# A change to a kernel

A Trainium2 kernel in Tile. Each change is traced through the code before it is run; then its result is given, and at the end why.

## The inputs

From the reference program:

~~~python
D_MODEL = 1024
BATCH = 1
SEQ = 1024
DEPTH = 1
N_MIXERS = 4
RMS_EPS = 1e-6
N_MOD = 6
SB_HEADS = 16
SB_HEAD_DIM = D_MODEL // SB_HEADS
SB_QBLOCK = 128
GLA_HEADS = 4
GLA_DK = D_MODEL // (2 * GLA_HEADS)
GLA_DV = D_MODEL // GLA_HEADS
GLA_GATE_RANK = 16
GLA_GATE_TAU = 16.0
GLA_CHUNK = 64
GLA_IN = 2 * GLA_HEADS * GLA_DK + 2 * GLA_HEADS * GLA_DV + GLA_GATE_RANK
CONV_WIDTH = 3
DIL_PATTERNS = ((128, 1), (512, 4), (2048, 16))
DIL_GROUPS = len(DIL_PATTERNS)
DIL_HEADS = 8
DIL_HEAD_DIM = 64
DIL_QBLOCK = 128
MOE_GROUPS = 4
MOE_PER_GROUP = 8
MOE_EXPERTS = MOE_GROUPS * MOE_PER_GROUP
MOE_TOPK = 2
MOE_D_FF = D_MODEL // 2
MOE_BLOCK = 128
N_SB = (DEPTH + 3) // N_MIXERS
N_GLA = (DEPTH + 2) // N_MIXERS
N_CONV = (DEPTH + 1) // N_MIXERS
N_DIL = DEPTH // N_MIXERS
kernel_name = "hybrid_sb_gla_conv_dilated_hmoe"
_drawn_inputs = setup_inputs
def setup_inputs(seed: int = 0) -> dict:
    key = jax.random.key(seed)
    keys = jax.random.split(key, 26)
    D = D_MODEL
    def nrm(i, shape, scale):
        return jax.random.normal(keys[i], shape, jnp.float32) * scale
    sb_w = SB_HEADS * SB_HEAD_DIM
    gla_dqk = GLA_HEADS * GLA_DK
    gla_dv = GLA_HEADS * GLA_DV
    dil_w = DIL_HEADS * DIL_HEAD_DIM
    return {
        "x": nrm(0, (BATCH, SEQ, D), 1.0),
        "c": nrm(1, (BATCH, D), 1.0),
        "ada_w": nrm(2, (DEPTH, D, N_MOD * D), 0.5 * D ** -0.5),
        "ada_b": nrm(3, (DEPTH, N_MOD * D), 0.01),
        "norm_g": 1.0 + nrm(4, (DEPTH, 2, D), 0.02),
        "final_g": 1.0 + nrm(5, (D,), 0.02),
        "sb_w_in": nrm(6, (N_SB, D, 3 * sb_w), D ** -0.5),
        "sb_w_out": nrm(7, (N_SB, sb_w, D), sb_w ** -0.5),
        "gla_w_in": nrm(8, (N_GLA, D, GLA_IN), D ** -0.5),
        "gla_w_gate_up": nrm(9, (N_GLA, GLA_GATE_RANK, gla_dqk), GLA_GATE_RANK ** -0.5),
        "gla_b_gate": nrm(10, (N_GLA, gla_dqk), 0.01),
        "gla_norm_g": 1.0 + nrm(11, (N_GLA, GLA_DV), 0.02),
        "gla_w_out": nrm(12, (N_GLA, gla_dv, D), gla_dv ** -0.5),
        "conv_w_in": nrm(13, (N_CONV, D, 3 * D), D ** -0.5),
        "conv_w": nrm(14, (N_CONV, CONV_WIDTH, D), CONV_WIDTH ** -0.5),
        "conv_b": nrm(15, (N_CONV, D), 0.01),
        "conv_w_out": nrm(16, (N_CONV, D, D), D ** -0.5),
        "dil_w_in": nrm(17, (N_DIL, D, DIL_GROUPS * 3 * dil_w), D ** -0.5),
        "dil_w_out": nrm(18, (N_DIL, dil_w, D), dil_w ** -0.5),
        "moe_w_grp": nrm(19, (DEPTH, D, MOE_GROUPS), D ** -0.5),
        "moe_b_grp": nrm(20, (DEPTH, MOE_GROUPS), 0.01),
        "moe_w_exp": nrm(21, (DEPTH, D, MOE_EXPERTS), D ** -0.5),
        "moe_b_exp": nrm(22, (DEPTH, MOE_EXPERTS), 0.01),
        "moe_w_gate": nrm(23, (DEPTH, MOE_EXPERTS, D, MOE_D_FF), D ** -0.5),
        "moe_w_up": nrm(24, (DEPTH, MOE_EXPERTS, D, MOE_D_FF), D ** -0.5),
        "moe_w_down": nrm(25, (DEPTH, MOE_EXPERTS, MOE_D_FF, D), MOE_D_FF ** -0.5),
    }
def setup_inputs(seed=0):
    import zlib
    import numpy as np
    out = dict(_drawn_inputs(seed))
    spreads = {}
    factors = {'ada_b': 4.209, 'norm_g': 5.038, 'final_g': 2.696, 'moe_b_grp': 8.0, 'moe_b_exp': 8.0}
    for name, (base, spread) in spreads.items():
        noise = np.random.default_rng([zlib.crc32(name.encode()), seed]).standard_normal(out[name].shape)
        drawn = base * np.exp(spread * noise) if base else spread * noise
        out[name] = __import__('jax').numpy.asarray(drawn.astype(out[name].dtype))
    for name, factor in factors.items():
        out[name] = (out[name] * factor).astype(out[name].dtype)
    return out
~~~

## The kernel

This version passes the check below. Parts that the changes do not touch are left out, as marked.

~~~python
import collections
import functools
import itertools
from contextlib import ExitStack
import concourse.bass as bass
import concourse.tile as tile
from concourse import mybir
from concourse.masks import make_identity
from concourse._compat import with_exitstack
F32 = mybir.dt.float32
F32R = mybir.dt.float32r
BF16 = mybir.dt.bfloat16
I32 = mybir.dt.int32
U32 = mybir.dt.uint32
AF = mybir.ActivationFunctionType
ALU = mybir.AluOpType
PSUM = bass.MemoryType.PSUM
DRAM = bass.MemoryType.DRAM
P = 128
D = 1024
T = 1024
NT = T // P
ND = D // P
H = 16
NP = H // 2
E = 32
FF = 512
NF = FF // P
EPS = 1e-6
NBLK = 46
RO = 6
LFIRST = 14
RM = 4
SLEAD = 2
BGLAG = 4
BG0, BG1, BGP, BGD = 64, 8, 4, 1
HT1 = 10
NADA = 6
AD0, AD1 = 3, 2
WQAT = (-3, 1)
WOAT = 84
OOB = 1 << 20
NEG = -1e30
def dap(ap, offset, pattern):
    return bass.AP(tensor=ap.tensor, offset=ap.offset + offset, ap=pattern)
@with_exitstack
def decoder_layer(ctx, tc, x, c, ada_w, ada_b, norm_g, final_g, w_in, w_out, w_grp, b_grp,
                  w_exp, b_exp, w_gate, w_up, w_down, out, dbg=None):
    nc = tc.nc
    AX = mybir.AxisListType.X
    ctx.enter_context(tc.manual_schedule())
    const = ctx.enter_context(tc.tile_pool(name="const", bufs=1))
    big = ctx.enter_context(tc.tile_pool(name="big", bufs=1))
    dram = ctx.enter_context(tc.tile_pool(name="dram", bufs=1, space=DRAM))
    ps = ctx.enter_context(tc.tile_pool(name="ps", bufs=1, space=PSUM))
    sm = ctx.enter_context(tc.tile_pool(name="sm", bufs=1))
    actx = ExitStack()
    sma = actx.enter_context(tc.tile_pool(name="sma", bufs=1))
    cnt = [0]
    turn = {}
    free_b = collections.deque((big, f"b{i}") for i in range(NBLK))
    free_m = collections.deque((ps, f"m{i}") for i in range(4))
    free_z = collections.deque((ps, f"z{i}") for i in range(2))
    held = {}
    def take(slots, shape, dt, nm):
        cnt[0] += 1
        if not slots:
            raise RuntimeError(f"no slot for {nm}: " + str(collections.Counter(v[3] for v in held.values() if v[1] is slots)))
        pool, tag = slots.popleft()
        t = pool.tile(list(shape), dt, tag=tag, name=f"{nm}{cnt[0]}")
        held[id(t)] = (t, slots, (pool, tag), nm)
        return t
    def free(*tiles):
        for t in tiles:
            _, slots, tag, _ = held.pop(id(t))
            slots.append(tag)
    def blk(shape=(P, 1024), dt=F32, nm="b"):
        return take(free_b, shape, dt, nm)
    def pm(shape=(P, 512), nm="pm"):
        return take(free_m, shape, F32, nm)
    def pz(nm="z"):
        return take(free_z, [P, 2, 512], F32, nm)
    def small(shape, dt=F32, nm="s", bufs=2, pool=sm):
        cnt[0] += 1
        k = turn[nm] = turn.get(nm, -1) + 1
        return pool.tile(list(shape), dt, tag=f"{nm}_{k % bufs}", name=f"{nm}{cnt[0]}", bufs=1)
    def mm3(pt, lh, ll, rh, rl, start, stop):
        nc.tensor.matmul(pt, lh, rh, start=start, stop=False)
        nc.tensor.matmul(pt, lh, rl, start=False, stop=False)
        nc.tensor.matmul(pt, ll, rh, start=False, stop=stop)
    def split(raw, hi_eng="s", lo_eng="v", keep=False):
        shape = list(raw.shape)
        hi, lo = blk(shape, F32R, nm="hi"), blk(shape, F32R, nm="lo")
        if hi_eng == "s":
            nc.scalar.copy(hi, raw)
        else:
            nc.vector.tensor_copy(hi, raw)
        (nc.vector if lo_eng == "v" else nc.gpsimd).tensor_tensor(lo, raw, hi, op=ALU.subtract)
        if not keep:
            free(raw)
        return hi, lo
    ident = const.tile([P, P], F32, name="ident")
    make_identity(nc, ident)
    ones = const.tile([P, 1], F32, name="ones")
    nc.vector.memset(ones, 1.0)
    epsc = const.tile([P, 1], F32, name="epsc")
    nc.vector.memset(epsc, EPS)
    mhalf = const.tile([P, 1], F32, name="mhalf")
    nc.vector.memset(mhalf, -0.5)
    o_d = dram.tile([D, T], F32, name="o_d")
    mod_d = dram.tile([1, 4096], F32, name="mod_d")
    h2_d = dram.tile([T, D], F32, name="h2_d")
    x1_d = dram.tile([T, D], F32, name="x1_d")
    y2_d = dram.tile([2 * T, D], F32, name="y2_d")
    rows = blk((72, P), nm="rows")
    nc.scalar.dma_start(rows[64:72, :], dap(c, 0, [[P, ND], [1, P]]))
    nc.scalar.dma_start(rows[0:48, :], dap(ada_b, 0, [[P, 48], [1, P]]))
    nc.scalar.dma_start(rows[48:64, :], dap(norm_g, 0, [[P, 16], [1, P]]))
    def rms_stats(xt):
        junk = blk(nm="junk")
        ss = small([P, 1], nm="ss")
        nc.scalar.activation(junk, xt, AF.Square, accum_out=ss)
        free(junk)
        ms = small([P, 1], nm="ms")
        nc.vector.tensor_scalar(ms, ss, 1.0 / D, EPS, op0=ALU.mult, op1=ALU.add)
        rstd = small([P, 1], nm="rstd", bufs=8)
        nc.gpsimd.tensor_tensor(rstd, ms, mhalf, op=ALU.pow)
        return rstd
    xh = {}
    def load_xh(half):
        for t in range(half * 4, half * 4 + 4):
            xh[t] = blk(nm="x")
            nc.sync.dma_start(xh[t], x[0, t * P:(t + 1) * P, :])
    def norm_x(half):
        ts = range(half * 4, half * 4 + 4)
        rst = [rms_stats(xh[t]) for t in ts]
        for t, r in zip(ts, rst):
            nc.scalar.activation(xh[t], xh[t], AF.Copy, scale=r)
    def load_v(cc):
        raws = []
        for j in range(2):
            r = blk((P, 4, 256), nm="wv")
            nc.sync.dma_start(r, dap(w_in, 4 * j * P * 3072 + 2048 + cc * 256,
                                     [[3072, P], [P * 3072, 4], [1, 256]]))
            raws.append(r)
        return raws
    def load_qk(hp, which):
        r = blk((P, ND, P), nm="wq")
        nc.sync.dma_start(r, dap(w_in, which * 1024 + hp * P, [[3072, P], [P * 3072, ND], [1, P]]))
        return r
    load_xh(0)
    wv_raw = load_v(0)
    pt = pm()
    nc.tensor.transpose(pt[:, :72], rows, ident[:72, :72])
    cols = const.tile([P, 72], F32, name="cols")
    nc.scalar.copy(cols, pt[:, :72])
    free(pt, rows)
    csig = const.tile([P, ND], F32, name="csig")
    nc.scalar.activation(csig, cols[:, 64:72], AF.Sigmoid)
    nc.vector.tensor_tensor(csig, csig, cols[:, 64:72], op=ALU.mult)
    bias_c = cols[:, 0:48]
    ng_c = cols[:, 48:64]
    norm_x(0)
    wv0 = [split(r, lo_eng="g", keep=True) for r in wv_raw]
    hTh = [blk(dt=F32R, nm="hTh") for _ in range(ND)]
    hTl = [blk(dt=F32R, nm="hTl") for _ in range(ND)]
    htp = {}
    def ht_transpose(half, d, pt=None):
        own = pt is None
        if own:
            pt = pm()
        for j in range(4):
            nc.tensor.transpose(pt[:, j * P:(j + 1) * P], xh[half * 4 + j][:, d * P:(d + 1) * P], ident)
        htp[half, d] = (pt, own)
    TT = {}
    def ht_evac(half, d):
        pt, own = htp.pop((half, d))
        sl = slice(half * 512, half * 512 + 512)
        if d % 2 == 0:
            TT[half, d // 2] = blk((P, 2, 512), nm="tt")
        tt = TT[half, d // 2][:, d % 2, :]
        nc.scalar.activation(hTh[d][:, sl], pt, AF.Copy, scale=s1c[:, d:d + 1])
        if d in (2, 4, 6):
            nc.scalar.activation(tt, pt, AF.Copy, scale=s1c[:, d:d + 1])
        else:
            nc.vector.tensor_scalar(tt, pt, s1c[:, d:d + 1], None, op0=ALU.mult)
        if own:
            free(pt)
        (nc.gpsimd if d in (1, 3, 5) else nc.vector).tensor_tensor(hTl[d][:, sl], tt, hTh[d][:, sl], op=ALU.subtract)
        if d == ND - 1:
            free(*[xh.pop(half * 4 + j) for j in range(4)])
    def ht_shift(half, d):
        sl = slice(half * 512, half * 512 + 512)
        tt = TT[half, d // 2][:, d % 2, :]
        nc.scalar.activation(hTh[d][:, sl], tt, AF.Identity, bias=sh1c[:, d:d + 1])
        nc.vector.scalar_tensor_tensor(hTl[d][:, sl], tt, sh1c[:, d:d + 1], hTh[d][:, sl],
                                       op0=ALU.add, op1=ALU.subtract)
        if d % 2:
            free(TT.pop((half, d // 2)))
    zt = [pz(), pz()]
    for d in range(7):
        ht_transpose(0, d, zt[d // 2][:, d % 2, :] if d < 4 else None)
    mod1 = const.tile([P, 16], F32, name="mod1")
    s1c = const.tile([P, ND], F32, name="s1c")
    sh1c = mod1[:, 0:8]
    ADA = {}
    def ada_load(s, k):
        ADA[s, k] = a = blk(nm="ada")
        nc.sync.dma_start(a, dap(ada_w, k * P * 6144 + s * 1024, [[6144, P], [1, 1024]]))
    def ada_sum(s, k):
        a = ADA.pop((s, k))
        if k == 0:
            ADA[s] = blk(nm="acc")
            nc.vector.tensor_scalar(ADA[s], a, csig[:, 0:1], None, op0=ALU.mult)
        else:
            nc.vector.scalar_tensor_tensor(ADA[s], a, csig[:, k:k + 1], ADA[s], op0=ALU.mult, op1=ALU.add)
        free(a)
    def ada_cols(s):
        acc = ADA.pop(s)
        pt = pm()
        for m in range(8):
            nc.tensor.matmul(pt[:, m:m + 1], acc[:, m * P:(m + 1) * P], ones, start=True, stop=True)
        free(acc)
        cs = slice(8 * s, 8 * s + 8)
        nc.vector.tensor_tensor(mod1[:, cs], pt[:, 0:8], bias_c[:, cs], op=ALU.add)
        free(pt)
    for k in range(ND):
        ada_load(1, k)
        ada_sum(1, k)
    ada_cols(1)
    nc.vector.scalar_tensor_tensor(s1c, mod1[:, 8:16], 1.0, ng_c[:, 0:8], op0=ALU.add, op1=ALU.mult)
    load_xh(1)
    for k in range(NADA):
        ada_load(0, k)
    for d in range(ND):
        ht_evac(0, d)
        if d == 1:
            ht_transpose(0, ND - 1, zt[0][:, 0, :])
    free(*zt)
    norm_x(1)
    def v_shift():
        acc, onesm = blk((P, 256), nm="va"), blk((P, P), nm="on")
        nc.gpsimd.memset(onesm, 1.0)
        for k in range(ND):
            w = wv_raw[k // 4][:, k % 4, :]
            if k == 0:
                nc.vector.tensor_scalar(acc, w, sh1c[:, 0:1], None, op0=ALU.mult)
            else:
                nc.vector.scalar_tensor_tensor(acc, w, sh1c[:, k:k + 1], acc, op0=ALU.mult, op1=ALU.add)
        free(*wv_raw)
        pt = pm()
        nc.tensor.matmul(pt[:, 0:256], onesm, acc, start=True, stop=True)
        free(acc, onesm)
        for v in VP[0]:
            nc.vector.tensor_tensor(v, v, pt[:, None, 0:256].to_broadcast([P, 4, 256]), op=ALU.add)
        free(pt)
    VP = {}
    def v_tile(cc, t):
        if t % 4 == 0:
            VP.setdefault(cc, []).append(blk((P, 4, 256), nm="v"))
        pt = pm()
        ts = slice(t * P, (t + 1) * P)
        for d in range(ND):
            h, l = WV[cc][d // 4]
            mm3(pt[:, 0:256], hTh[d][:, ts], hTl[d][:, ts], h[:, d % 4, :], l[:, d % 4, :],
                d == 0, d == ND - 1)
            if d % 2 and d < ND - 1:
                yield
        nc.vector.tensor_copy(VP[cc][t // 4][:, t % 4, :], pt[:, 0:256])
        free(pt)
        if t == NT - 1:
            for w in WV.pop(cc):
                free(*w)
        yield
    def vproj(cc):
        return itertools.chain(*[v_tile(cc, t) for t in range(NT)])
    QK = {}
    def qk_half(hp, which, half):
        if half == 0:
            QK.setdefault(hp, []).extend(blk(dt=F32R, nm="qk") for _ in range(2))
        hi, lo = QK[hp][2 * which:2 * which + 2]
        wh, wl = WQ[hp, which]
        sl = slice(half * 512, half * 512 + 512)
        pt = pm()
        for d in range(ND):
            mm3(pt, wh[:, d, :], wl[:, d, :], hTh[d][:, sl], hTl[d][:, sl], d == 0, d == ND - 1)
            if d < ND - 1:
                yield
        nc.scalar.copy(hi[:, sl], pt)
        nc.vector.tensor_tensor(lo[:, sl], pt, hi[:, sl], op=ALU.subtract)
        free(pt)
        if half == 1:
            free(*WQ.pop((hp, which)))
        yield
    def proj(hp):
        return itertools.chain(*[qk_half(hp, which, half) for which in range(2) for half in range(2)])
    acc2 = {}
    rowq = []
    wait = [0]
    def ada2():
        todo = [(q, j) for q in range(8) for j in range(4)]
        raws = {}
        def load(n):
            if n < len(todo):
                q, j = todo[n]
                raws[n] = a = blk((P, 2, 512), nm="ad2")
                nc.sync.dma_start(a, dap(ada_w, 2 * j * P * 6144 + 2048 + q * 512,
                                         [[6144, P], [P * 6144, 2], [1, 512]]))
        for n in range(BGD):
            load(n)
        for n, (q, j) in enumerate(todo):
            load(n + BGD)
            if q % 2 == 0 and j == 0:
                acc2[q // 2] = blk((P, 2, 512), nm="acc2")
            ac = acc2[q // 2][:, q % 2, :]
            a = raws.pop(n)
            for k in (2 * j, 2 * j + 1):
                if k == 0:
                    nc.vector.tensor_scalar(ac, a[:, 0, :], csig[:, 0:1], None, op0=ALU.mult)
                else:
                    nc.vector.scalar_tensor_tensor(ac, a[:, k % 2, :], csig[:, k:k + 1], ac,
                                                   op0=ALU.mult, op1=ALU.add)
            free(a)
            if j == 3:
                rowq.append(q)
            yield
    def ada2_row(q):
        pt = pm()
        nc.tensor.matmul(pt[0:1, :], ones, acc2[q // 2][:, q % 2, :], start=True, stop=True)
        mr = blk((1, 512), nm="mr")
        nc.sync.dma_start(mr, dap(ada_b, 2048 + q * 512, [[512, 1], [1, 512]]))
        nc.vector.tensor_tensor(mr, pt[0:1, :], mr, op=ALU.add)
        free(pt)
        nc.gpsimd.dma_start(mod_d[0:1, q * 512:(q + 1) * 512], mr)
        free(mr)
        if q % 2:
            free(acc2.pop(q // 2))
    def bg_step():
        advance(bg, 1)
        if rowq:
            wait[0] += 1
            if wait[0] >= BGLAG:
                wait[0] = 0
                ada2_row(rowq.pop(0))
    def advance(g, n):
        for _ in range(n):
            if next(g, "end") == "end":
                return
    def run_all(g):
        for _ in g:
            pass
    AU = {}
    AT = {}
    carry = {}
    def s_unit(hp, i, cch):
        qh, ql, kh, kl = QK[hp]
        n = min(512, (i + 1) * P - cch * 512)
        diag = cch == i // 4
        z = pz()
        qs = slice(i * P, (i + 1) * P)
        ks = slice(cch * 512, cch * 512 + n)
        for n_, (a, b) in enumerate(((qh, kh), (qh, kl), (ql, kh))):
            for h in range(2):
                hs = slice(64 * h, 64 * h + 64)
                nc.tensor.matmul(z[:, h, :n], a[hs, qs], b[hs, ks], start=n_ == 0, stop=n_ == 2)
        p = blk((P, 2, 512), nm="p")
        s = small([P, 2, 513], nm="S", bufs=3, pool=sma)
        nc.scalar.activation(s[:, :, :n], z[:, :, :n], AF.Sigmoid, scale=-0.125)
        nc.scalar.activation(p[:, :, :n], z[:, :, :n], AF.Sigmoid, scale=0.125)
        if diag:
            for t, f in ((s, 1.0), (p, 0.0)):
                nc.gpsimd.affine_select(t[:, :, n - P:n], t[:, :, n - P:n], pattern=[[0, 2], [-1, P]],
                                        compare_op=ALU.is_gt, fill=f, base=0, channel_multiplier=1)
            nc.gpsimd.memset(s[:, :, n:n + 1], 1.0)
        else:
            CP[hp, i, cch] = carry[hp]
        free(z)
        SU.append((hp, i, cch, p, s, n))
        carry[hp] = s
    SU = []
    CP = {}
    def s_scan():
        if not SU:
            return
        hp, i, cch, p, s, n = SU.pop(0)
        if (hp, i, cch) in CP:
            nc.vector.tensor_copy(s[:, :, n:n + 1], CP.pop((hp, i, cch))[:, :, 0:1])
        for h in range(2):
            r = s[:, h, 0:n][:, ::-1]
            nc.vector.tensor_tensor_scan(r, r, r, s[:, h, n:n + 1], op0=ALU.mult, op1=ALU.bypass)
        nc.vector.tensor_tensor(p[:, :, :n], p[:, :, :n], s[:, :, 1:n + 1], op=ALU.mult)
        AU[hp, i, cch] = p
    def t_micro(hp, i):
# ... lines 394 to 398 left out
        def one(p, h, cch, nj):
            pt = pm((P, 4, P))
            for j in range(nj):
                nc.tensor.transpose(pt[:, j, :], p[:, h, j * P:(j + 1) * P], ident)
            nc.scalar.copy(at[h][cch][:, 0:nj, qo:qo + P], pt[:, 0:nj, :])
            free(pt)
            if h == 1:
                free(p)
        ops = []
        for cch in range(i // 4 + 1):
            p = AU.pop((hp, i, cch))
            for h in range(2):
                ops.append(functools.partial(one, p, h, cch, min(4, i + 1 - cch * 4)))
        return ops
    def av_micro(hp, g):
        vt = VP[hp // 2]
        vo = (hp % 2) * P
        nj = 2 * g + 2
        box = []
        def one(j0):
            at = AT[hp, g]
            if j0 == 0:
                box.append(pm())
            pa = box[0]
            for j in (j0, j0 + 1):
                q0 = P if j == nj - 1 else 0
                for h in range(2):
                    nc.tensor.matmul(pa[64 * h:64 * h + 64, q0:256],
                                     vt[j // 4][:, j % 4, vo + 64 * h:vo + 64 * h + 64],
                                     at[h][j // 4][:, j % 4, q0:256], start=j == 0, stop=j == nj - 1)
# ... lines 429 to 440 left out
    NU = len(units)
    pend = []
    def due(n_):
        ops = []
        for item in [q for q in pend if q[0] <= n_]:
            pend.remove(item)
            ops += item[1](*item[2:])
        return ops
    def weave(ops, fill, nf):
        advance(fill, nf)
        for op in ops:
            op()
# ... lines 453 to 459 left out
    WQ, WV, LQ, LV = {}, {0: wv0}, {}, {}
    def weights(n_):
        for d, at, fn in ((2, wq_at, lambda k: LQ.__setitem__(k, load_qk(*k))),
                          (0, wq_at, lambda k: WQ.__setitem__(k, split(LQ.pop(k)))),
                          (2, wv_at, lambda k: LV.__setitem__(k, load_v(k))),
                          (0, wv_at, lambda k: WV.__setitem__(k, [split(r) for r in LV.pop(k)]))):
            k = at.get(n_ + d)
            if k is not None:
                fn(k)
    wo_raw, wo = {}, []
    def load_wo(d):
        if d < ND:
            wo_raw[d] = r = blk(nm="wor")
            nc.sync.dma_start(r, w_out[0, d * P:(d + 1) * P, :])
    def load_o(t):
        r = blk((P, ND, P), nm="or")
        nc.sync.dma_start(r, o_d[:, t * P:(t + 1) * P].rearrange("(d p) q -> p d q", p=P))
        return r
    def mod_row(i, nm):
        b = blk(nm=nm)
        nc.sync.dma_start(b, mod_d[0:1, i * 1024:(i + 1) * 1024].to_broadcast([P, 1024]))
        return b
    def load_x(t):
        xt = blk(nm="xr")
        nc.sync.dma_start(xt, x[0, t * P:(t + 1) * P, :])
        return xt
    OR, XR, OT, ROW = {}, {}, {}, {}
    wr = const.tile([P, ND, 40], F32, name="wr")
# ... lines 488 to 490 left out
    br = const.tile([P, 40], F32, name="br")
# ... lines 492 to 494 left out
    io128 = const.tile([P, P], F32, name="io128")
    nc.gpsimd.iota(io128, pattern=[[1, P]], base=0, channel_multiplier=0, allow_small_or_imprecise_dtypes=True)
    iogrp = const.tile([P, 32], F32, name="iogrp")
    nc.gpsimd.iota(iogrp, pattern=[[1, 4], [0, 8]], base=0, channel_multiplier=0, allow_small_or_imprecise_dtypes=True)
    tokv = const.tile([P, 2, NT], F32, name="tokv")
    nc.gpsimd.iota(tokv, pattern=[[1024, 2], [P, NT]], base=-OOB, channel_multiplier=1,
                   allow_small_or_imprecise_dtypes=True)
    tri = const.tile([P, P], BF16, name="tri")
# ... lines 503 to 505 left out
    onesb = const.tile([P, P], BF16, name="onesb")
    nc.vector.memset(onesb, 1.0)
    macc0 = const.tile([P, 32], BF16, name="macc0")
    nc.vector.memset(macc0, 0.0)
    mcum = [macc0]
    posall = const.tile([P, 2 * NT], F32, name="posall")
    cb = const.tile([P, 40], F32, name="cb")
    def rows_load():
        g1r, sh2r, s2r = (mod_row(i, nm) for i, nm in enumerate(("g1r", "sh2r", "s2r")))
        ngr = blk(nm="ngr")
        nc.sync.dma_start(ngr, dap(norm_g, 1024, [[0, P], [1, 1024]]))
        nc.vector.scalar_tensor_tensor(s2r, s2r, 1.0, ngr, op0=ALU.add, op1=ALU.mult)
        free(ngr)
        ROW.update(g1=g1r, sh2=sh2r, s2=s2r)
    H2 = {}
    ST = {}
    def l_transpose(t, src, q):
        if q == 0:
            ST[t] = blk((P, ND, P), nm="sT")
        pt = pm((P, 4, P))
        for j in range(4):
            nc.tensor.transpose(pt[:, j, :], src[:, (4 * q + j) * P:(4 * q + j + 1) * P], ident)
        nc.scalar.copy(ST[t][:, 4 * q:4 * q + 4, :], pt)
        free(pt)
    def l_mm(t):
        sT = ST.pop(t)
        pl = pm()
        for d in range(ND):
            nc.tensor.matmul(pl[:, 0:40], sT[:, d, :], wr[:, d, :], start=d == 0, stop=d == ND - 1)
        free(sT)
        return pl
    def o_unit(t):
# ... lines 538 to 543 left out
        ss = small([P, 2], nm="ss2")
        z = [pz(), pz()]
        def post(nh):
            ns = slice(nh * 512, nh * 512 + 512)
            nc.vector.tensor_tensor(x1[:, ns], z[nh][:, 0, :], ROW["g1"][:, ns], op=ALU.mult)
            free(z[nh])
            nc.vector.tensor_tensor(x1[:, ns], x1[:, ns], xt[:, ns], op=ALU.add)
            nc.scalar.activation(xt[:, ns], x1[:, ns], AF.Square, accum_out=ss[:, nh:nh + 1])
            nc.vector.tensor_tensor(u[:, ns], x1[:, ns], ROW["s2"][:, ns], op=ALU.mult)
            H2[t] = (u, None)
        for n in range(2 * ND):
# ... lines 555 to 561 left out
            if n < 2 * ND - 1:
                yield
        nc.gpsimd.dma_start(x1_d[ts, :], x1)
        if dbg == "x1":
            nc.sync.dma_start(out[0, ts, :], x1)
        free(*osp)
        free(xt, x1)
        ms = small([P, 1], nm="ms")
        nc.vector.tensor_tensor(ms, ss[:, 0:1], ss[:, 1:2], op=ALU.add)
        nc.vector.tensor_scalar(ms, ms, 1.0 / D, EPS, op0=ALU.mult, op1=ALU.add)
        rstd = small([P, 1], nm="rstd2", bufs=3)
        nc.gpsimd.tensor_tensor(rstd, ms, mhalf, op=ALU.pow)
        H2[t] = (u, rstd)
        yield
    def h2_unit(t):
        u, rstd = H2[t]
        h2 = blk(nm="h2")
        if t < NT - 1:
            nc.vector.scalar_tensor_tensor(h2, u, rstd, ROW["sh2"], op0=ALU.mult, op1=ALU.add)
        else:
            nc.scalar.activation(h2, u, AF.Copy, scale=rstd)
            nc.gpsimd.tensor_tensor(h2, h2, ROW["sh2"], op=ALU.add)
        nc.gpsimd.dma_start(h2_d[t * P:(t + 1) * P, :], h2)
        if dbg == "h2":
            nc.sync.dma_start(out[0, t * P:(t + 1) * P, :], h2)
        free(h2)
    def r_logits(t):
        u, rstd = H2.pop(t)
        pl = l_mm(t)
        free(u)
        H2[t] = (pl, rstd)
    def top8(src, n, nm):
        m = small([P, 8], nm=nm + "m")
        nc.vector.max(m, src)
        i = small([P, 8], U32, nm=nm + "i")
        nc.vector.max_index(i, m, src)
        f = small([P, n], nm=nm + "f")
        nc.vector.tensor_copy(f, i[:, 0:n])
        return m, f
    def r_pick(t):
        pl, rstd = H2.pop(t)
        L = small([P, 40], nm="L")
        nc.vector.scalar_tensor_tensor(L, pl[:, 0:40], rstd, cb, op0=ALU.mult, op1=ALU.add)
        free(pl)
        gm, gf = top8(L[:, 0:8], 1, "g")
        inl = small([P, 32], nm="inl")
        nc.vector.tensor_scalar(inl, iogrp, gf, NEG, op0=ALU.not_equal, op1=ALU.mult)
        nc.vector.tensor_tensor(inl, inl, L[:, 8:40], op=ALU.add)
        em, ef = top8(inl, 2, "e")
        Mf = [small([P, 32], nm="M1", bufs=3), small([P, 32], nm="M2", bufs=3)]
        for k in range(2):
            nc.vector.tensor_scalar(Mf[k], io128[:, 0:32], ef[:, k:k + 1], None, op0=ALU.is_equal)
        Mb = small([P, 32], BF16, nm="Mb", bufs=3)
        nc.vector.tensor_tensor(Mb, Mf[0], Mf[1], op=ALU.add)
        df = small([P, 4], nm="df")
        nc.vector.tensor_scalar(df, L[:, 0:4], gm[:, 0:1], None, op0=ALU.subtract)
        e1, e2 = small([P, 4], nm="e1"), small([P, 4], nm="e2")
        nc.scalar.activation(e1, df, AF.Sigmoid)
        nc.scalar.activation(e2, df, AF.Sigmoid, scale=-1.0)
        dm = small([P, 1], nm="dm")
        nc.vector.tensor_tensor(dm, em[:, 0:1], em[:, 1:2], op=ALU.subtract)
        gt = small([P, 2], nm="gt")
        nc.scalar.activation(gt[:, 0:1], dm, AF.Sigmoid)
        nc.scalar.activation(gt[:, 1:2], dm, AF.Sigmoid, scale=-1.0)
        for k in range(2):
            nc.vector.tensor_scalar(vals[:, 2 * t + k, 0, :], Mf[k], tokv[:, k, t:t + 1], None, op0=ALU.mult)
        mprev = mcum[-1]
        mnext = small([P, 32], BF16, nm="macc", bufs=4)
        nc.vector.tensor_tensor(mnext, mprev, Mb, op=ALU.add)
        mcum.append(mnext)
        nc.vector.reciprocal(e2, e2)
        den = small([P, 1], nm="den")
# ... lines 634 to 639 left out
    def r_pos(t):
        Mb, mprev, Mf = H2.pop(t)
        pp = pm()
        nc.tensor.matmul(pp[:, 0:32], tri, Mb, start=True, stop=False)
        nc.tensor.matmul(pp[:, 0:32], onesb, mprev, start=False, stop=True)
        H2[t] = (pp, Mf)
    def r_slot(t):
        pp, Mf = H2.pop(t)
        oh = []
        for k in range(2):
# ... lines 650 to 653 left out
            ohs = small([P, P], nm="ohs", bufs=3)
            nc.vector.tensor_scalar(ohs, io128, posall[:, tk:tk + 1], None, op0=ALU.is_equal)
            oh.append(ohs)
        free(pp)
        H2[t] = oh
    def r_table(t):
        for k, ohs in enumerate(H2.pop(t)):
            tk = 2 * t + k
            nc.tensor.matmul(tblp[:, 0:64], ohs, vals[:, tk].rearrange("p a e -> p (a e)"),
                             start=tk == 0, stop=tk == 2 * NT - 1)
    MU = []
    for e in range(E + 1):
# ... lines 666 to 669 left out
    RAW = {}
    SPL = {}
    def m_load(n):
        if n >= len(MU):
            return
        kind, e, q = MU[n]
        rs = []
        for j in range(2):
            if kind == "gu":
                r = blk((P, 2, 512), nm="wr")
                nc.sync.dma_start(r, (w_gate, w_up)[j][0, e, q * 256:(q + 1) * 256, :].rearrange(
                    "(p k) f -> p k f", p=P))
            else:
                r = blk(nm="wr")
                nc.sync.dma_start(r, w_down[0, e, (q + j) * P:(q + j + 1) * P, :])
            rs.append(r)
        RAW[n] = rs
    nload = [0]
    def m_fill(reserve, upto=LFIRST):
        while len(free_b) - 2 >= reserve and nload[0] < min(upto, len(MU)):
            m_load(nload[0])
            nload[0] += 1
    def m_split(n):
        if n >= len(MU):
            return
        rs = RAW.pop(n)
        SPL[n] = [split(r, lo_eng="g" if (n % 6 == 1 and j == 1) else "v") for j, r in enumerate(rs)]
    def o_stream():
        for t in range(NT):
            for k, _ in enumerate(o_unit(t)):
                if k == 5 and t + 1 < NT:
                    OT[t + 1] = split(OR.pop(t + 1), lo_eng="g")
                elif k == 6 and t + 1 < NT:
                    XR[t + 1] = load_x(t + 1)
                elif k == 12 and t + 2 < NT:
                    OR[t + 2] = load_o(t + 2)
                if t == 0:
                    if k in (2, 4):
                        l_transpose("sh2", ROW["sh2"], k // 2 - 1)
                    elif k == 6:
                        pl = l_mm("sh2")
                        nc.vector.tensor_tensor(cb, pl[:, 0:40], br, op=ALU.add)
                        free(pl)
                else:
                    if k == 2:
                        h2_unit(t - 1)
                    elif k == 4:
                        l_transpose(t - 1, H2[t - 1][0], 1)
                    elif k == 7:
                        r_logits(t - 1)
                    elif k == 8:
                        r_pick(t - 1)
                    if t == NT - 1 and k == 14:
                        r_pos(t - 1)
                        r_slot(t - 1)
                if t >= 2:
                    if k == 1:
                        r_pos(t - 2)
                        r_slot(t - 2)
                    elif k == 5:
                        r_table(t - 2)
                if k == 13:
                    l_transpose(t, H2[t][0], 0)
                if k == 15:
                    m_fill(RO)
                yield
    first = itertools.chain(*[v_tile(0, t) for t in range(NT)],
                            *[qk_half(0, w, half) for half in range(2) for w in range(2)])
    bg = ada2()
    wq0 = []
    for n_, _ in enumerate(first):
        if HT1 <= n_ < HT1 + ND:
            ht_transpose(1, n_ - HT1)
            ht_evac(1, n_ - HT1)
        k, r = divmod(n_ - AD0, AD1)
        if r == 0 and 0 <= k < ND:
            ada_sum(0, k)
            if k + NADA < ND:
                ada_load(0, k + NADA)
            elif k + NADA < ND + 2:
                wq0.append(load_qk(0, k + NADA - ND))
            if k == ND - 1:
                ada_cols(0)
                for d in range(ND):
                    ht_shift(0, d)
                for w in range(2):
                    WQ[0, w] = split(wq0[w])
        if n_ == 4 * NT + 1:
            v_shift()
        if 4 * NT + 2 <= n_ < 4 * NT + 2 + ND:
            ht_shift(1, n_ - 4 * NT - 2)
        if n_ >= BG0 and n_ % BG1 == 0:
            bg_step()
        if n_ >= 32 and n_ % 4 == 3:
            weights((n_ - 67) // 4)
    vgen = None
    n_ = 0
    for hp in range(NP):
        fill = []
        steps = 0
        if hp + 1 < NP:
            fill.append(proj(hp + 1))
            steps += 32
        if hp % 2 == 0 and hp + 2 < NP:
            vgen = vproj(hp // 2 + 1)
        if vgen is not None:
            fill.append(itertools.islice(vgen, 16) if hp % 2 == 0 else vgen)
            steps += 17
        fill = itertools.chain(*fill)
        for u, (i, cch) in enumerate(units):
            weights(n_)
            d = n_ - WOAT
            if -2 <= d < ND - 2:
                load_wo(d + 2)
            if 0 <= d < ND:
                wo.append(split(wo_raw.pop(d), lo_eng="gv"[d % 2]))
            if hp == NP - 1:
                if u == 6:
                    OR[0] = load_o(0)
                if u == 10:
                    OT[0] = split(OR.pop(0))
                    rows_load()
                if u == 11:
                    OR[1] = load_o(1)
                    XR[0] = load_x(0)
            s_unit(hp, i, cch)
            if u == NU - 1:
                free(*QK.pop(hp))
            weave(due(n_), fill, steps * (u + 1) // NU - steps * u // NU)
            s_scan()
            if hp < BGP:
                bg_step()
            if cch == 0:
                pend.append((n_ + 3, t_micro, hp, i))
                if i % 2 == 1:
                    pend.append((n_ + 4, av_micro, hp, i // 2))
            n_ += 1
        run_all(fill)
        if hp == NP - 2:
            free(*hTh, *hTl)
    vals = blk((P, 2 * NT, 2, 32), nm="vals")
    tblp = pm(nm="tblp")
    ost = o_stream()
    for k in range(n_, n_ + 6):
        weave(due(k), ost if dbg != "o" else iter(()), 4)
    actx.close()
    more = ctx.enter_context(tc.tile_pool(name="more", bufs=1))
    free_b.extend((more, f"c{i}") for i in range(3))
    if dbg == "o":
        for t in range(8):
            tmp = blk()
            nc.sync.dma_start(tmp, o_d[t * P:(t + 1) * P, :])
            nc.sync.dma_start(out[0, t * P:(t + 1) * P, :], tmp)
        return
    run_all(ost)
    t = NT - 1
    m_fill(0)
    l_transpose(t, H2[t][0], 1)
# ... lines 828 to 835 left out
    if dbg in ("x1", "h2"):
        return
    def tables(src, n, nm):
        wrap = small([P, n], nm=nm + "w", bufs=1, pool=more)
        nc.vector.tensor_scalar(wrap, src[:, 0, :], 1024.0 - OOB, -1024.0, op0=ALU.is_ge, op1=ALU.mult)
        gi = small([P, n], I32, nm=nm + "gi", bufs=1, pool=more)
        nc.vector.scalar_tensor_tensor(gi, src[:, 0, :], float(OOB), wrap, op0=ALU.add, op1=ALU.add)
        si = small([P, n], I32, nm=nm + "si", bufs=1, pool=more)
        nc.vector.tensor_scalar(si, src[:, 0, :], float(OOB), None, op0=ALU.add)
        gate = small([P, n], nm=nm + "g", bufs=1, pool=more)
        nc.vector.tensor_copy(gate, src[:, 1, :])
        return gate, si, gi
    xgs = [blk(nm="xg") for i in range(3)]
    for g in xgs:
        nc.gpsimd.memset(g, 0.0)
    ysr = [blk(nm="ys") for i in range(2)]
    gate, sidx, gidx = tables(tblp[:, 0:64].rearrange("p (a e) -> p a e", a=2), 32, "tb")
    free(tblp)
    def gather(xg, idx):
        nc.gpsimd.indirect_dma_start(out=xg[:, :], out_offset=None, in_=h2_d[:, :],
                                     in_offset=bass.IndirectOffsetOnAxis(ap=idx, axis=0),
                                     bounds_check=T - 1, oob_is_err=False)
    scat = []
    def scatter(ys, idx):
        s = nc.gpsimd.indirect_dma_start(out=y2_d[:, :], out_offset=bass.IndirectOffsetOnAxis(ap=idx, axis=0),
                                         in_=ys[:, :], in_offset=None, bounds_check=2 * T - 1, oob_is_err=False)
        for o in scat:
            tc.declare_no_dep(s.ins, o.ins, reason="each token row of a choice belongs to one expert")
        scat.append(s)
    XT = {}
    GU = {}
    HH = {}
    def x_chunk(xg, c):
        k0 = c // 2 * 256 + c % 2
        return xg[:, k0:k0 + 255:2]
    def xt_unit(e):
        xg = xgs[e % 3]
        h, l = blk((P, ND, P), F32R, nm="xTh"), blk((P, ND, P), F32R, nm="xTl")
        for q in range(2):
            pt = pm((P, 4, P))
            for j in range(4):
                nc.tensor.transpose(pt[:, j, :], x_chunk(xg, 4 * q + j), ident)
            sl = slice(4 * q, 4 * q + 4)
            nc.scalar.copy(h[:, sl, :], pt)
            nc.vector.tensor_tensor(l[:, sl, :], pt, h[:, sl, :], op=ALU.subtract)
            free(pt)
        XT[e] = (h, l)
    def gu_mm(n, e, q):
# ... lines 884 to 888 left out
        for k2 in range(2):
            k = 2 * q + k2
            for s in range(2):
                nc.tensor.matmul(gu[:, s, :], xh_[:, k, :], sp[s][0][:, k2, :], start=k == 0, stop=False)
            for s in range(2):
                nc.tensor.matmul(gu[:, s, :], xh_[:, k, :], sp[s][1][:, k2, :], start=False, stop=False)
            for s in range(2):
                nc.tensor.matmul(gu[:, s, :], xl_[:, k, :], sp[s][0][:, k2, :], start=False, stop=k == ND - 1)
        for s in sp:
            free(*s)
    def act_unit(e):
        gu = GU.pop(e)
        free(*XT.pop(e))
        sg = blk((P, 512), nm="sg")
        nc.scalar.activation(sg, gu[:, 0, :], AF.Sigmoid)
        nc.vector.tensor_tensor(sg, sg, gu[:, 0, :], op=ALU.mult)
        nc.vector.tensor_tensor(sg, sg, gu[:, 1, :], op=ALU.mult)
        free(gu)
        HH[e] = sg
    def ht_unit(e):
        hh = HH.pop(e)
        pt = pm((P, 4, P))
        for j in range(4):
            nc.tensor.transpose(pt[:, j, :], hh[:, j * P:(j + 1) * P], ident)
        free(hh)
        hhl = blk((P, 2, 4, P), F32R, nm="hhl")
        hth, htl = hhl[:, 0], hhl[:, 1]
        nc.scalar.copy(hth, pt)
        nc.vector.tensor_tensor(htl, pt, hth, op=ALU.subtract)
        free(pt)
        HH[e] = hhl
    def dn_mm(n, e, f0):
        if f0 == 0:
            GU["y", e] = [pm(), pm()]
        py = GU["y", e]
        hth, htl = HH[e][:, 0], HH[e][:, 1]
        sp = SPL.pop(n)
        for j in range(2):
            f = f0 + j
            for a, b in ((hth, 0), (hth, 1), (htl, 0)):
                for nh in range(2):
                    ns = slice(nh * 512, nh * 512 + 512)
                    nc.tensor.matmul(py[nh], a[:, f, :], sp[j][b][:, ns],
                                     start=f == 0 and a is hth and b == 0, stop=f == NF - 1 and a is htl)
        for s in sp:
            free(*s)
    g2r = mod_row(3, "g2r")
    def y_unit(e):
        py = GU.pop(("y", e))
        free(HH.pop(e))
        ys = ysr[e % 2]
        for nh in range(2):
            nc.scalar.activation(ys[:, nh * 512:nh * 512 + 512], py[nh], AF.Copy, scale=gate[:, e:e + 1])
        free(*py)
        (nc.vector if e == E - 1 else nc.gpsimd).tensor_tensor(ys, ys, g2r, op=ALU.mult)
        scatter(ys, sidx[:, e:e + 1])
# ... lines 945 to 968 left out
        nc.vector.tensor_scalar(xb, xb, 1.0, float(P), op0=ALU.add, op1=ALU.mult)
# ... lines 970 to 1073 left out
    FX = {}
    def f_load(t):
        ya, yb = blk(nm="ya"), blk(nm="yb")
        nc.sync.dma_start(ya, y2_d[t * P:(t + 1) * P, :])
        nc.sync.dma_start(yb, y2_d[T + t * P:T + (t + 1) * P, :])
        FX[t] = (ya, yb)
# ... lines 1080 to 1084 left out
        ss = small([P, 1], nm="ss", bufs=3, pool=more)
        nc.scalar.activation(yb, x1, AF.Square, accum_out=ss)
        ms = small([P, 1], nm="fms", bufs=3, pool=more)
        nc.scalar.activation(ms, ss, AF.Identity, scale=1.0 / D, bias=epsc)
        rstd = small([P, 1], nm="frstd", bufs=3, pool=more)
        nc.gpsimd.tensor_tensor(rstd, ms, mhalf, op=ALU.pow)
        free(ya, yb)
        FX[t] = rstd
    def f_out(t):
        x1 = x1s[t]
        nc.vector.scalar_tensor_tensor(x1, x1, FX.pop(t), fgr, op0=ALU.mult, op1=ALU.mult)
        nc.scalar.dma_start(out[0, t * P:(t + 1) * P, :], x1)
# ... lines 1097 to 1105 left out
_INS = ["x", "c", "ada_w", "ada_b", "norm_g", "final_g", "sb_w_in", "sb_w_out", "moe_w_grp", "moe_b_grp",
        "moe_w_exp", "moe_b_exp", "moe_w_gate", "moe_w_up", "moe_w_down"]
def kernel(**inputs):
# ... lines 1109 to 1115 left out
    for name in _INS:
        a = _np.ascontiguousarray(inputs[name])
        arrays[f"in_{name}_dram"] = a
        args.append(nc.dram_tensor(f"in_{name}_dram", a.shape, _mybir.dt.from_np(a.dtype), kind="ExternalInput").ap())
    args.append(nc.dram_tensor("out_0_dram", (1, T, D), F32, kind="ExternalOutput").ap())
# ... lines 1121 to 1125 left out
~~~

## The check

Each version is built for the chip and then run in the instruction-level simulator with its race detector on. The run must end, and the outputs must be finite and agree with the reference within bounds. A version can fail by a data race, a semaphore race, a deadlock, NaN or inf, wrong values, a read of memory that it has not written, or a refusal by the build. The simulator fills memory that was never written with NaN and refuses most reads of bytes that still belong to an earlier tile. Tile gives a tile its slot at its first write; tiles of one tag take their slots in the order in which the code first writes them, while other ready work may be reordered; a deadlock over slots is found when the kernel is built. The race detector takes semaphore waits and drains, with what follows from them, as order. Queue order serves between TensorE's matmuls and transposes, except in the row-tile case below; on another engine it does not order a compute instruction's write after an earlier compute instruction's read, whatever the distance. It also counts as data races, when nothing orders them, two engines on one PSUM bank and 32-partition quadrant, reads included; two matmuls from different row tiles of one tiling mode into one bank and quadrant; and two Pool instructions in which different Q7 cores both read or both write the same 16 partitions, the cores being counted from each operand's start partition. A wait on an engine's compute instruction covers its earlier compute instructions. Most reads of SBUF or PSUM bytes last written under another tensor's name are refused, padding included.

## Change 1, to the kernel above

~~~diff
--- before.py
+++ after.py
@@ -34,9 +34,17 @@
 SLEAD = 2
 BGLAG = 4
 BG0, BG1, BGP, BGD = 64, 8, 4, 1
-HT1 = 10
-NADA = 6
-AD0, AD1 = 3, 2
+AD0 = 4
+AD1 = 2
+WQ0 = (8, 11)
+ADC = 22
+QKB = 25
+HT1 = 23
+HT2 = 25
+HT3 = 40
+VB = 36
+EVA = ((1, 3, 5, 7), (2, 4, 6))
+EVG = ((0, 2, 4, 6), (1, 3, 5))
 WQAT = (-3, 1)
 WOAT = 84
 OOB = 1 << 20
@@ -122,7 +130,7 @@
         nc.scalar.activation(junk, xt, AF.Square, accum_out=ss)
         free(junk)
         ms = small([P, 1], nm="ms")
-        nc.vector.tensor_scalar(ms, ss, 1.0 / D, EPS, op0=ALU.mult, op1=ALU.add)
+        nc.scalar.activation(ms, ss, AF.Identity, scale=1.0 / D, bias=epsc)
         rstd = small([P, 1], nm="rstd", bufs=8)
         nc.gpsimd.tensor_tensor(rstd, ms, mhalf, op=ALU.pow)
         return rstd
@@ -173,33 +181,45 @@
             nc.tensor.transpose(pt[:, j * P:(j + 1) * P], xh[half * 4 + j][:, d * P:(d + 1) * P], ident)
         htp[half, d] = (pt, own)
     TT = {}
+    TT = {}
     def ht_evac(half, d):
         pt, own = htp.pop((half, d))
         sl = slice(half * 512, half * 512 + 512)
         if d % 2 == 0:
             TT[half, d // 2] = blk((P, 2, 512), nm="tt")
         tt = TT[half, d // 2][:, d % 2, :]
-        nc.scalar.activation(hTh[d][:, sl], pt, AF.Copy, scale=s1c[:, d:d + 1])
-        if d in (2, 4, 6):
-            nc.scalar.activation(tt, pt, AF.Copy, scale=s1c[:, d:d + 1])
+        sc = s1c[:, d:d + 1]
+        sh = sh1c[:, d:d + 1]
+        if half == 0:
+            nc.scalar.activation(hTh[d][:, sl], pt, AF.Copy, scale=sc)
         else:
-            nc.vector.tensor_scalar(tt, pt, s1c[:, d:d + 1], None, op0=ALU.mult)
+            nc.scalar.activation(hTh[d][:, sl], pt, AF.Identity, scale=sc, bias=sh)
+        if d in EVA[half]:
+            if half == 0:
+                nc.scalar.activation(tt, pt, AF.Copy, scale=sc)
+            else:
+                nc.scalar.activation(tt, pt, AF.Identity, scale=sc, bias=sh)
+        else:
+            nc.vector.tensor_scalar(tt, pt, sc, None if half == 0 else sh, op0=ALU.mult,
+                                    **({} if half == 0 else dict(op1=ALU.add)))
         if own:
             free(pt)
-        (nc.gpsimd if d in (1, 3, 5) else nc.vector).tensor_tensor(hTl[d][:, sl], tt, hTh[d][:, sl], op=ALU.subtract)
+        (nc.gpsimd if d in EVG[half] else nc.vector).tensor_tensor(hTl[d][:, sl], tt, hTh[d][:, sl], op=ALU.subtract)
+        if half == 1 and d % 2:
+            free(TT.pop((1, d // 2)))
         if d == ND - 1:
             free(*[xh.pop(half * 4 + j) for j in range(4)])
-    def ht_shift(half, d):
-        sl = slice(half * 512, half * 512 + 512)
-        tt = TT[half, d // 2][:, d % 2, :]
+    def ht_shift(d):
+        sl = slice(0, 512)
+        tt = TT[0, d // 2][:, d % 2, :]
         nc.scalar.activation(hTh[d][:, sl], tt, AF.Identity, bias=sh1c[:, d:d + 1])
         nc.vector.scalar_tensor_tensor(hTl[d][:, sl], tt, sh1c[:, d:d + 1], hTh[d][:, sl],
                                        op0=ALU.add, op1=ALU.subtract)
         if d % 2:
-            free(TT.pop((half, d // 2)))
+            free(TT.pop((0, d // 2)))
     zt = [pz(), pz()]
-    for d in range(7):
-        ht_transpose(0, d, zt[d // 2][:, d % 2, :] if d < 4 else None)
+    for d in range(ND - 1):
+        ht_transpose(0, d, zt[d % 2][:, d // 4, :] if d % 4 < 2 else None)
     mod1 = const.tile([P, 16], F32, name="mod1")
     s1c = const.tile([P, ND], F32, name="s1c")
     sh1c = mod1[:, 0:8]
@@ -230,30 +250,57 @@
     ada_cols(1)
     nc.vector.scalar_tensor_tensor(s1c, mod1[:, 8:16], 1.0, ng_c[:, 0:8], op0=ALU.add, op1=ALU.mult)
     load_xh(1)
-    for k in range(NADA):
+    wq_raw = [load_qk(0, 0), load_qk(0, 1)]
+    for k in range(ND):
         ada_load(0, k)
+    ht_transpose(0, ND - 1)
     for d in range(ND):
         ht_evac(0, d)
-        if d == 1:
-            ht_transpose(0, ND - 1, zt[0][:, 0, :])
-    free(*zt)
     norm_x(1)
-    def v_shift():
-        acc, onesm = blk((P, 256), nm="va"), blk((P, P), nm="on")
-        nc.gpsimd.memset(onesm, 1.0)
+    def w_shift(ws, n):
+        acc = blk((P, n), nm="wa")
         for k in range(ND):
-            w = wv_raw[k // 4][:, k % 4, :]
+            w = ws[k // (ND // len(ws))][:, k % (ND // len(ws)), :]
             if k == 0:
                 nc.vector.tensor_scalar(acc, w, sh1c[:, 0:1], None, op0=ALU.mult)
             else:
                 nc.vector.scalar_tensor_tensor(acc, w, sh1c[:, k:k + 1], acc, op0=ALU.mult, op1=ALU.add)
-        free(*wv_raw)
+        free(*ws)
+        return acc
+    def v_shift():
+        acc, onesm = w_shift(wv_raw, 256), blk((P, P), nm="on")
+        nc.gpsimd.memset(onesm, 1.0)
         pt = pm()
         nc.tensor.matmul(pt[:, 0:256], onesm, acc, start=True, stop=True)
         free(acc, onesm)
-        for v in VP[0]:
-            nc.vector.tensor_tensor(v, v, pt[:, None, 0:256].to_broadcast([P, 4, 256]), op=ALU.add)
+        nc.vector.tensor_tensor(VP[0][0], VP[0][0], pt[:, None, 0:256].to_broadcast([P, 4, 256]), op=ALU.add)
         free(pt)
+    qkb = const.tile([P, 2], F32, name="qkb")
+    qkp = []
+    def qk_shift():
+        pt = pm()
+        for w in range(2):
+            acc = w_shift([wq_raw[w]], P)
+            nc.tensor.matmul(pt[:, w:w + 1], acc, ones, start=True, stop=True)
+            free(acc)
+        nc.vector.tensor_copy(qkb, pt[:, 0:2])
+        free(pt)
+    def qk_first():
+        for w in range(2):
+            wh, wl = WQ[0, w]
+            pt = pm()
+            qkp.append(pt)
+            for d in range(ND):
+                mm3(pt, wh[:, d, :], wl[:, d, :], hTh[d][:, 0:512], hTl[d][:, 0:512], d == 0, d == ND - 1)
+                yield
+    def qk_first_out():
+        QK[0] = [blk(dt=F32R, nm="qk") for _ in range(4)]
+        for w, pt in enumerate(qkp):
+            hi, lo = QK[0][2 * w:2 * w + 2]
+            nc.scalar.activation(hi[:, 0:512], pt, AF.Identity, bias=qkb[:, w:w + 1])
+            nc.vector.scalar_tensor_tensor(lo[:, 0:512], pt, qkb[:, w:w + 1], hi[:, 0:512],
+                                           op0=ALU.add, op1=ALU.subtract)
+            free(pt)
     VP = {}
     def v_tile(cc, t):
         if t % 4 == 0:
@@ -733,31 +780,33 @@
                 if k == 15:
                     m_fill(RO)
                 yield
-    first = itertools.chain(*[v_tile(0, t) for t in range(NT)],
-                            *[qk_half(0, w, half) for half in range(2) for w in range(2)])
+    first = itertools.chain(*[v_tile(0, t) for t in range(4)], qk_first(), *[v_tile(0, t) for t in range(4, NT)],
+                            qk_half(0, 0, 1), qk_half(0, 1, 1))
     bg = ada2()
-    wq0 = []
     for n_, _ in enumerate(first):
-        if HT1 <= n_ < HT1 + ND:
-            ht_transpose(1, n_ - HT1)
-            ht_evac(1, n_ - HT1)
         k, r = divmod(n_ - AD0, AD1)
         if r == 0 and 0 <= k < ND:
             ada_sum(0, k)
-            if k + NADA < ND:
-                ada_load(0, k + NADA)
-            elif k + NADA < ND + 2:
-                wq0.append(load_qk(0, k + NADA - ND))
-            if k == ND - 1:
-                ada_cols(0)
-                for d in range(ND):
-                    ht_shift(0, d)
-                for w in range(2):
-                    WQ[0, w] = split(wq0[w])
-        if n_ == 4 * NT + 1:
+        if n_ in WQ0:
+            w = WQ0.index(n_)
+            WQ[0, w] = split(wq_raw[w], keep=True)
+        if n_ == ADC:
+            ada_cols(0)
+        if n_ == QKB:
+            qk_shift()
+        d = n_ - HT1
+        if 0 <= d < ND:
+            ht_transpose(1, d, zt[d % 2][:, d % 4 // 2, :])
+        d = n_ - HT2
+        if 0 <= d < ND:
+            ht_evac(1, d)
+        if n_ == 31:
+            qk_first_out()
+        if n_ == VB:
             v_shift()
-        if 4 * NT + 2 <= n_ < 4 * NT + 2 + ND:
-            ht_shift(1, n_ - 4 * NT - 2)
+            free(*zt)
+        if HT3 <= n_ < HT3 + ND:
+            ht_shift(n_ - HT3)
         if n_ >= BG0 and n_ % BG1 == 0:
             bg_step()
         if n_ >= 32 and n_ % 4 == 3:
~~~

### Trace

1. The diff, hunk by hunk.
- Constants: `NADA` goes; `HT1`, `AD0` move; `WQ0`, `ADC`, `QKB`, `HT2`, `HT3`, `VB`, `EVA`, `EVG` appear.
- `rms_stats`: `ms` moves from VectorE to ScalarE, with `bias=epsc`.
- `ht_evac`: half 1 applies the shift directly and frees its own `TT`; engine choices change. `ht_shift` serves half 0 only.
- Half 0 transposes: `zt[d % 2][:, d // 4, :]` or an own `m` bank; d=7 takes an own bank.
- Eight `ada` blocks and two `wq_raw` blocks are loaded up front; `free(*zt)` moves later.
- New `w_shift`, `qk_shift`, `qk_first`, `qk_first_out`; const `qkb` [P,2]; `v_shift` corrects only `VP[0][0]`.
- The `first` generator and its loop are reordered.

2. Trip numbers. `v_tile` yields at d=1,3,5 and once at the end, so 4 per tile. Tiles 0..3 are n_=0..15. `qk_first` yields 16 times: w=0 at 16..23, w=1 at 24..31. Tiles 4..7 are 32..47, and the two `qk_half` are 48..63. That totals 64, as before (32+32), so `BG0`=64 still never fires here and `weights` still runs at n_=35..63.

3. `rms_stats`. `epsc` is memset before any call. `activation(ms, ss, AF.Identity, scale=1.0 / D, bias=epsc)` computes ss/D+EPS, the same value. By the Trainium skill's ScalarE page, scale and bias may be an immediate and a [P,1] pointer. The accumulator result `ss` is now read on the engine that wrote it; Tile tracks that read-after-write and emits its semaphore. Closed.

4. PSUM `m` slots before the loop. The first `pt` took m0 and returned it: the queue is m1,m2,m3,m0. Own transposes are d=2 (m1), d=3 (m2), d=6 (m3). `ada_cols(1)` takes m0 and frees it; `ht_transpose(0, 7)` takes m0. Is a fifth ever wanted? No: `ht_evac` frees d=2,3,6,7 before `first` begins, and `norm_x(1)` takes none. The `zt` parts are d=0 zt0/0, d=1 zt1/0, d=4 zt0/1, d=5 zt1/1, all distinct. Each [P,2,512] F32 part is 2 KiB, one bank.

5. `m` slots in the loop. n_=16: qkp[0]. n_=22: plus `ada_cols`, 2. n_=24: qkp[1], 2. n_=25: plus `qk_shift`, 3. n_=31: both are freed in `qk_first_out`. n_=36: tile 5 plus `v_shift`, 2. The limit of 4 holds.

6. Half 1 transposes at n_=23+d, evacuations at 25+d. Could d=4 overwrite d=0 unread? d=4 goes to zt0/0 at n_=27; `ht_evac(1, 0)` was traced at n_=25. At n_=27 the body transposes d=4 (zt0/0), then evacuates d=2 (zt0/1): another bank. d=7 goes to zt1/1 at n_=30, after d=3 was evacuated at n_=28. The d=0 transpose follows the half 0 read of zt0/0. These reads and writes are of one tensor, so Tile orders them across engines by bank, ScalarE against VectorE reads included. `free(*zt)` at 36 follows the last evacuation at 32; the next `pz()` is in `s_unit`. Closed.

7. Are half 1 columns written before use? `v_tile(0,4)` reads hT[0],hT[1] on the way to n_=32; those were evacuated at 25 and 26. d=6 and d=7 are read on the way to n_=35; they were evacuated at 31 and 32. All writers come first in trace order. `xh[4..7]` were loaded and scaled by `norm_x(1)` before the loop.

8. Shift values. `ada_sum(0,k)` falls at n_=4,6,...,18, and `ada_cols(0)` at 22 writes mod1[:,0:8]. First readers: n_=25 in `qk_shift` and `ht_evac(1,0)`. In half 0, `sh = sh1c[...]` only builds a slice and reads nothing. Closed.

9. Is the shift counted exactly once?
- V tiles 0..3 use unshifted h and fill `VP[0][0]` by n_=15; `v_shift` at 36 adds sum sh*w through the all-ones matmul to that block only. Tiles 4..7 use shifted h and fill `VP[0][1]`.
- Q and K half 0: `mm3` over unshifted `hTh[d][:, 0:512]`, finished at n_=31, then bias `qkb`. `w_shift([wq_raw[w]], P)` gives ws[0][:,k,:] for k=0..7; `matmul(pt[:, w:w+1], acc, ones)` is acc.T@ones, one value per output channel, which is the output partition of Q and K. Correct.
- Q and K half 1 use shifted columns and no bias.
- `ht_shift(d)` at 40..47 rewrites columns 0:512. Readers of the unshifted values were all traced earlier, and tiles 4..7 read columns from 512 on. Later projections see shifted h once.

10. Two `start=True` matmuls in one bank in `qk_shift`: the skill's PSUM page says the first-matmul flag clears bits and not data, and column 0 never accumulates again. Its value survives until `tensor_copy(qkb, pt[:, 0:2])`. The two `qk_first` groups sit in separate `m` tiles, so neither clears the other's bits.

11. Operands. `tensor_scalar(tt, pt, sc, sh, mult, add)` has one PSUM tensor and two F32 [P,1] scalars of one dtype: legal. The GpSimd subtractions in `EVG` read `tt` and `hTh` in SBUF, never `pt`. In `qk_first_out`, `scalar_tensor_tensor` has one PSUM input and one SBUF input, and gives (pt+b)-hi. The half 1 high part may round differently from `tt`, but hi+lo reproduces `tt` to the split's precision.

12. Block slots, 46 available. x 4, wv_raw 2, wv0 4, hT 16: 26. `xh` half 1: 30; wq_raw: 32; ada 8: 40; four `TT`: 44 just before d=7 frees four `xh`, so 40. `norm_x(1)` junk makes 41 briefly. In the loop: V block 41; the n_=4 accumulator gives 42, then 41; n_=6: 40; n_=8: 39, then the split makes 41; n_=10: 40; n_=11: 42; n_=18: 38; n_=22: 37. After `qk_shift` 35. n_=31: TT and four `QK[0]` make 40; the V block makes 41; n_=32 returns to 36. Does the queue run empty? Peak 44 of 46, so no. `weights` starts at 35 with occupancy at 36 and falling; its key table is partly left out, but its times are unchanged.

13. Lifetimes. Are raws freed too soon? `split(wq_raw[w], keep=True)` at 8 and 11 retains them, and `w_shift` frees them after its last read at 25. `wv_raw` is freed at 36. `WQ[0,w]` is freed by `qk_half(0,w,1)`, after `qk_first`. `TT.pop((1, d // 2))` follows the GpSimd or VectorE subtraction for both members. `TT[0,*]` goes in `ht_shift` at odd d. Every free follows the tile's last traced access, so a waiting slot depends only on earlier work: no cycle.

14. `QK[0]` has columns 0:512 written at 31 and 512:1024 by `qk_half`, ending at 55 and 63, before the first `s_unit`. `qk_half` with half 1 skips `setdefault`, and the list of four exists. The second `TT = {}` precedes any entry.

15. Weighing. The omitted bodies (`t_micro`, `av_micro` and others) are untouched. The riskiest new access is the reuse of the `zt` banks for half 1, closed by `ht_evac(1, d)` being traced two trips before the overwriting transpose; next is the 44-block peak, closed by `free(*[xh.pop(half * 4 + j) ...])`. No fault was found, so the forecast is that it passes.

Verdict before the run: it passes the check (chance of passing: 90 in 100).

### Result

The version passed the check.

## Why change 1 passed

A near version read memory that it had not written, or went out of bounds:

~~~text
RuntimeError: Attempt to read data for sbuf tensor qk117_620 (id: 125) accessed memory that's potentially conflicting with
  - acc97_384 (line 78, id: 112)
~~~

From that version to this one:

~~~diff
--- before.py
+++ after.py
@@ -35,5 +35,5 @@
 BGLAG = 4
 BG0, BG1, BGP, BGD = 64, 8, 4, 1
-AD0 = 3
+AD0 = 4
 AD1 = 2
 WQ0 = (8, 11)
@@ -131,5 +131,5 @@
         free(junk)
         ms = small([P, 1], nm="ms")
-        nc.vector.tensor_scalar(ms, ss, 1.0 / D, EPS, op0=ALU.mult, op1=ALU.add)
+        nc.scalar.activation(ms, ss, AF.Identity, scale=1.0 / D, bias=epsc)
         rstd = small([P, 1], nm="rstd", bufs=8)
         nc.gpsimd.tensor_tensor(rstd, ms, mhalf, op=ALU.pow)
@@ -220,5 +220,5 @@
     zt = [pz(), pz()]
     for d in range(ND - 1):
-        ht_transpose(0, d, zt[d // 2][:, d % 2, :] if d < 4 else None)
+        ht_transpose(0, d, zt[d % 2][:, d // 4, :] if d % 4 < 2 else None)
     mod1 = const.tile([P, 16], F32, name="mod1")
     s1c = const.tile([P, ND], F32, name="s1c")
@@ -290,8 +290,8 @@
             wh, wl = WQ[0, w]
             pt = pm()
+            qkp.append(pt)
             for d in range(ND):
                 mm3(pt, wh[:, d, :], wl[:, d, :], hTh[d][:, 0:512], hTl[d][:, 0:512], d == 0, d == ND - 1)
                 yield
-            qkp.append(pt)
     def qk_first_out():
         QK[0] = [blk(dt=F32R, nm="qk") for _ in range(4)]
@@ -797,5 +797,5 @@
         d = n_ - HT1
         if 0 <= d < ND:
-            ht_transpose(1, d, zt[d % 4 // 2][:, d % 2, :])
+            ht_transpose(1, d, zt[d % 2][:, d % 4 // 2, :])
         d = n_ - HT2
         if 0 <= d < ND:
~~~

The fragile spot is the hand-off from `qk_first` to `qk_first_out`. The generator yields inside its `d` loop, and its last yield, w=1 and d=7, is trip n_=31. The loop body then calls `qk_first_out()` while the generator is still suspended. What keeps this right is `qkp.append(pt)` directly after `pt = pm()`: both tiles are listed by n_=24, so `for w, pt in enumerate(qkp)` fills columns 0:512 of all four `QK[0]` tiles.

In the near version the append followed the `d` loop. Q's tile was appended on the resume for n_=24, but K's only on the resume for n_=32. At n_=31 the list held one entry, so columns 0:512 of K's high and low tiles were never written; `qk_half(0, 1, 1)` writes only 512:1024. The message fits: `qk117_620` was read where an earlier tile, `acc97_384`, had left its bytes. That `qk117` is one of K's two tiles, read by a score matmul in `s_unit`, is likely; the message names neither. The deciding rule, from the check and the message, is that most reads of bytes still belonging to an earlier tile are refused, the one in the message among them. The late append would also have left K's PSUM tile unfreed; that effect was not isolated in a run.

On a chip. No chip run of this version is shown, and a pass in the simulator leaves that open.

The trace in hindsight. The forecast was right. Steps 2, 5 and 14 carry it: w=1 ends at n_=31, `qkp[1]` is listed from n_=24, and columns 0:512 are written at 31. The gap is that step 5's "both are freed in `qk_first_out`" was asserted without setting the place of `qkp.append(pt)` against the last yield, and step 14 did not ask how many entries the list holds. The weighing named the `zt` reuse and the 44-block peak as riskiest, not this hand-off. The recounts agree: 64 trips, four `m` slots held before the loop and at most 3 in it, and a peak of 44 of 46 blocks in this opening part of the kernel. The pass settles the doubt about the `weights` key table for this build and run.

To carry over. When a generator's work is collected by code in the loop that drives it, check that every list entry is made before the yield of the trip on which it is read; statements after the last yield run one trip later.
